# Reordering the vector engine's work around the last convolution tiles, the step-size bias and the first SGU projection

A Trainium2 kernel in raw Bass, reviewed for correctness before it was run.

## The reference

~~~python
import math
import jax, jax.numpy as jnp
from jax import lax
import numpy as np
D_MODEL = 1024
BATCH = 1
SEQ = 128
DEPTH = 2
DEC_BATCH = 1
DEC_SEQ = 256
PAST_LEN = 128
GRID_W = 64
N_EVEN = (DEPTH + 1) // 2
N_ODD = DEPTH // 2
N_MOD = 6
EPS = 1e-6
SSD_HEADDIM = 64
SSD_HEADS = D_MODEL // SSD_HEADDIM
D_SSD = SSD_HEADS * SSD_HEADDIM
SSD_GROUPS = 4
SSD_STATE = 128
SSD_CHUNK = 128
CONV_W = 5
CONV_CH = D_SSD + 2 * SSD_GROUPS * SSD_STATE
D_SGU = D_MODEL
SGU_GROUPS = 4
SGU_GDIM = D_SGU // SGU_GROUPS
SGU_CHUNK = 128
IN_COLS = D_SSD + CONV_CH + 2 * SSD_HEADS + 2 * D_SGU
MLA_HEADS = 8
Q_RANK = 384
KV_RANK = 256
QK_NOPE = 128
QK_ROPE = 64
V_HEAD = 128
QK_DIM = QK_NOPE + QK_ROPE
ROPE_AXIS = QK_ROPE // 2
ROPE_THETA = 10000.0
Q_BLOCK = 128
D_FF = 2816
N_EXPERTS = 8
TOP_K = 2
MOE_BLOCK = 128
kernel_name = 'hybrid_ssd_sgu_mla_dit_step'
def rms_norm(x):
    xf = x.astype(jnp.float32)
    return (xf * lax.rsqrt(jnp.mean(xf * xf, axis=-1, keepdims=True) + EPS)).astype(x.dtype)
def modulate(x, shift, scale):
    return rms_norm(x) * (1 + scale) + shift
def decay_matrix(cs):
    t = cs.shape[-1]
    lower = jnp.tril(jnp.ones((t, t), dtype=bool))
    return jnp.exp(jnp.where(lower, cs[..., :, None] - cs[..., None, :], -jnp.inf))
def ssd_scan(x, dt, a, bm, cm, init_state):
    f32 = jnp.float32
    b, l, h, p = x.shape
    nc = l // SSD_CHUNK
    hpg = h // SSD_GROUPS
    xc = (x.astype(f32) * dt[..., None]).reshape(b, nc, SSD_CHUNK, h, p)
    ac = jnp.moveaxis((dt * a).reshape(b, nc, SSD_CHUNK, h), 3, 1)
    a_cs = jnp.cumsum(ac, axis=-1)
    bc = bm.astype(f32).reshape(b, nc, SSD_CHUNK, SSD_GROUPS, SSD_STATE)
    cc = cm.astype(f32).reshape(b, nc, SSD_CHUNK, SSD_GROUPS, SSD_STATE)
    cb = jnp.repeat(jnp.einsum('bclgn,bcsgn->bcgls', cc, bc), hpg, axis=2)
    y_diag = jnp.einsum('bchls,bhcls,bcshp->bclhp', cb, decay_matrix(a_cs), xc)
    b_h = jnp.repeat(bc, hpg, axis=3)
    c_h = jnp.repeat(cc, hpg, axis=3)
    decay_to_end = jnp.exp(a_cs[..., -1:] - a_cs)
    chunk_states = jnp.einsum('bclhn,bhcl,bclhp->bchpn', b_h, decay_to_end, xc)
    chunk_states = jnp.concatenate([init_state.astype(f32)[:, None], chunk_states], axis=1)
    chunk_cs = jnp.cumsum(jnp.pad(a_cs[..., -1], ((0, 0), (0, 0), (1, 0))), axis=-1)
    states = jnp.einsum('bhzc,bchpn->bzhpn', decay_matrix(chunk_cs), chunk_states)
    y_off = jnp.einsum('bclhn,bchpn,bhcl->bclhp', c_h, states[:, :-1], jnp.exp(a_cs))
    y = (y_diag + y_off).reshape(b, l, h, p).astype(x.dtype)
    return y, states[:, -1].astype(init_state.dtype)
def centred_dwconv(x, w, bias):
    k = w.shape[0]
    pad = k // 2
    l = x.shape[1]
    xp = jnp.pad(x, ((0, 0), (pad, pad), (0, 0)))
    return sum(xp[:, i:i + l] * w[i] for i in range(k)) + bias
def spatial_gating(u, v, sgu_norm, w_sp, b_sp):
    b, l, _ = v.shape
    nc = l // SGU_CHUNK
    vb = (rms_norm(v) * sgu_norm).reshape(b, nc, SGU_CHUNK, SGU_GROUPS, SGU_GDIM)
    sv = jnp.einsum('gts,bcsgd->bctgd', w_sp, vb) + b_sp.T[:, :, None]
    return u * sv.reshape(b, l, D_SGU)
def ssd_sgu_mixer(h, init_state, w_in, conv_w, conv_b, dt_bias, a_log, d_skip, ssd_norm,
                  sgu_norm, w_sp, b_sp, w_out):
    b, l, _ = h.shape
    i1 = D_SSD
    i2 = i1 + CONV_CH
    i3 = i2 + 2 * SSD_HEADS
    i4 = i3 + D_SGU
    z, xbc, dt_raw, u, v = jnp.split(h @ w_in, [i1, i2, i3, i4], axis=-1)
    xbc = jax.nn.silu(centred_dwconv(xbc, conv_w, conv_b))
    xs, bm, cm = jnp.split(xbc, [D_SSD, D_SSD + SSD_GROUPS * SSD_STATE], axis=-1)
    xs = xs.reshape(b, l, SSD_HEADS, SSD_HEADDIM)
    bm = bm.reshape(b, l, SSD_GROUPS, SSD_STATE)
    cm = cm.reshape(b, l, SSD_GROUPS, SSD_STATE)
    dt = jax.nn.softplus(dt_raw.astype(jnp.float32).reshape(b, l, 2, SSD_HEADS) + dt_bias.astype(jnp.float32))
    a = -jnp.exp(a_log.astype(jnp.float32))
    y_f, s_f = ssd_scan(xs, dt[:, :, 0], a[0], bm, cm, init_state[:, 0])
    y_b, s_b = ssd_scan(xs[:, ::-1], dt[:, ::-1, 1], a[1], bm[:, ::-1], cm[:, ::-1], init_state[:, 1])
    y = y_f + y_b[:, ::-1] + xs * d_skip[:, None]
    y = rms_norm(y.reshape(b, l, D_SSD) * jax.nn.silu(z)) * ssd_norm
    y_sgu = spatial_gating(u, v, sgu_norm, w_sp, b_sp)
    out = jnp.concatenate([y, y_sgu], axis=-1) @ w_out
    return out, jnp.stack([s_f, s_b], axis=1)
def rope_rotate(x, ang):
    m = ang.shape[-1]
    cos = jnp.cos(ang)[:, None, :].astype(x.dtype)
    sin = jnp.sin(ang)[:, None, :].astype(x.dtype)
    x1, x2 = x[..., :m], x[..., m:]
    return jnp.concatenate([x1 * cos - x2 * sin, x1 * sin + x2 * cos], axis=-1)
def axial_rope(x):
    l = x.shape[1]
    rows = l // GRID_W
    row = jnp.repeat(jnp.arange(rows), GRID_W).astype(jnp.float32)
    col = jnp.tile(jnp.arange(GRID_W), rows).astype(jnp.float32)
    inv = ROPE_THETA ** (-jnp.arange(0, ROPE_AXIS, 2, dtype=jnp.float32) / ROPE_AXIS)
    xr = x[..., QK_NOPE:QK_NOPE + ROPE_AXIS]
    xc = x[..., QK_NOPE + ROPE_AXIS:]
    return jnp.concatenate([x[..., :QK_NOPE], rope_rotate(xr, row[:, None] * inv),
                            rope_rotate(xc, col[:, None] * inv)], axis=-1)
def mla_queries(h, w_dq, q_a_norm, w_uq, q_norm):
    b, l, _ = h.shape
    q = (rms_norm(h @ w_dq) * q_a_norm) @ w_uq
    return rms_norm(q.reshape(b, l, MLA_HEADS, QK_DIM)) * q_norm
def mla_compress_kv(h, w_dkv, kv_a_norm):
    kv_a = h @ w_dkv
    return rms_norm(kv_a[..., :KV_RANK]) * kv_a_norm, kv_a[..., KV_RANK:]
def mla_expand_kv(c_kv, k_pe, w_ukv, k_norm):
    b, l, _ = c_kv.shape
    kv = (c_kv @ w_ukv).reshape(b, l, MLA_HEADS, QK_NOPE + V_HEAD)
    k = jnp.concatenate([kv[..., :QK_NOPE],
                         jnp.broadcast_to(k_pe[:, :, None, :], (b, l, MLA_HEADS, QK_ROPE))], axis=-1)
    return rms_norm(k) * k_norm, kv[..., QK_NOPE:]
def attention(q, k, v):
    b, lq, h, dh = q.shape
    nb = lq // Q_BLOCK
    qb = jnp.moveaxis(q.reshape(b, nb, Q_BLOCK, h, dh), 1, 0)
    scale = dh ** -0.5
    def one_block(qi):
        s = jnp.einsum('bqhd,bkhd->bhqk', qi, k, preferred_element_type=jnp.float32) * scale
        p = jax.nn.softmax(s, axis=-1).astype(v.dtype)
        return jnp.einsum('bhqk,bkhd->bqhd', p, v)
    o = lax.map(one_block, qb)
    return jnp.moveaxis(o, 0, 1).reshape(b, lq, h, v.shape[-1])
def mla_output(o, w_o):
    b, l = o.shape[:2]
    return o.reshape(b, l, MLA_HEADS * V_HEAD) @ w_o
def swiglu(h, wg, wu, wd):
    return (jax.nn.silu(h @ wg) * (h @ wu)) @ wd
def moe_swiglu(h, w_router, wg, wu, wd):
    shp = h.shape
    t = h.reshape(-1, shp[-1])
    n_tok = t.shape[0]
    logits = jnp.einsum('td,de->te', t, w_router, preferred_element_type=jnp.float32)
    top_logit, top_e = lax.top_k(logits, TOP_K)
    gates = jax.nn.softmax(top_logit, axis=-1)
    n_assign = n_tok * TOP_K
    flat_e = top_e.reshape(-1)
    order = jnp.argsort(flat_e)
    e_sorted = flat_e[order]
    tok_sorted = order // TOP_K
    gate_sorted = gates.reshape(-1)[order]
    counts = jnp.bincount(flat_e, length=N_EXPERTS)
    padded = (counts + MOE_BLOCK - 1) // MOE_BLOCK * MOE_BLOCK
    pad_end = jnp.cumsum(padded)
    pad_start = pad_end - padded
    start = jnp.cumsum(counts) - counts
    dest = pad_start[e_sorted] + (jnp.arange(n_assign) - start[e_sorted])
    n_rows = -(-n_assign // MOE_BLOCK) * MOE_BLOCK + N_EXPERTS * MOE_BLOCK
    n_blocks = n_rows // MOE_BLOCK
    buf = jnp.zeros((n_rows, shp[-1]), t.dtype).at[dest].set(t[tok_sorted])
    block_e = jnp.minimum(jnp.searchsorted(pad_end, jnp.arange(n_blocks) * MOE_BLOCK, side='right'),
                          N_EXPERTS - 1)
    def expert_block(args):
        xb, e = args
        return (jax.nn.silu(xb @ wg[e]) * (xb @ wu[e])) @ wd[e]
    out = lax.map(expert_block, (buf.reshape(n_blocks, MOE_BLOCK, shp[-1]), block_e)).reshape(n_rows, shp[-1])
    y = jnp.zeros_like(t).at[tok_sorted].add(out[dest] * gate_sorted[:, None].astype(t.dtype))
    return y.reshape(shp)
def setup_inputs(seed: int = 0) -> dict:
    key = jax.random.key(seed)
    ks = iter(jax.random.split(key, 48))
    f32 = jnp.float32
    def nrm(shape, scale):
        return jax.random.normal(next(ks), shape, f32) * scale
    def gain(shape):
        return 1.0 + nrm(shape, 0.02)
    dt0 = jnp.exp(jax.random.uniform(next(ks), (N_EVEN, 2, SSD_HEADS), f32,
                                     minval=math.log(1e-3), maxval=math.log(1e-1)))
    dt_bias = dt0 + jnp.log(-jnp.expm1(-dt0))
    a_log = jnp.log(jax.random.uniform(next(ks), (N_EVEN, 2, SSD_HEADS), f32, minval=1.0, maxval=16.0))
    return {
        'x_prompt': nrm((BATCH, SEQ, D_MODEL), 1.0),
        'x_sample': nrm((DEC_BATCH, DEC_SEQ, D_MODEL), 1.0),
        'c': nrm((DEC_BATCH, D_MODEL), 1.0),
        'state_ssm': nrm((DEC_BATCH, N_EVEN, 2, SSD_HEADS, SSD_HEADDIM, SSD_STATE), 0.5),
        'cache_ckv': nrm((DEC_BATCH, N_ODD, PAST_LEN, KV_RANK), 1.0),
        'cache_kpe': nrm((DEC_BATCH, N_ODD, PAST_LEN, QK_ROPE), 1.0),
        'c_ctx': nrm((D_MODEL,), 1.0),
        'w_mod': nrm((DEPTH, D_MODEL, N_MOD * D_MODEL), 0.5 * D_MODEL ** -0.5),
        'b_mod': nrm((DEPTH, N_MOD * D_MODEL), 0.02),
        'w_in': nrm((N_EVEN, D_MODEL, IN_COLS), D_MODEL ** -0.5),
        'conv_w': nrm((N_EVEN, CONV_W, CONV_CH), CONV_W ** -0.5),
        'conv_b': nrm((N_EVEN, CONV_CH), 0.02),
        'dt_bias': dt_bias,
        'a_log': a_log,
        'd_skip': gain((N_EVEN, SSD_HEADS)),
        'ssd_norm': gain((N_EVEN, D_SSD)),
        'sgu_norm': gain((N_EVEN, D_SGU)),
        'w_sp': nrm((N_EVEN, SGU_GROUPS, SGU_CHUNK, SGU_CHUNK), SGU_CHUNK ** -0.5),
        'b_sp': gain((N_EVEN, SGU_GROUPS, SGU_CHUNK)),
        'w_out': nrm((N_EVEN, D_SSD + D_SGU, D_MODEL), (D_SSD + D_SGU) ** -0.5),
        'ffn_w_gate': nrm((N_EVEN, D_MODEL, D_FF), D_MODEL ** -0.5),
        'ffn_w_up': nrm((N_EVEN, D_MODEL, D_FF), D_MODEL ** -0.5),
        'ffn_w_down': nrm((N_EVEN, D_FF, D_MODEL), D_FF ** -0.5),
        'w_dq': nrm((N_ODD, D_MODEL, Q_RANK), D_MODEL ** -0.5),
        'q_a_norm': gain((N_ODD, Q_RANK)),
        'w_uq': nrm((N_ODD, Q_RANK, MLA_HEADS * QK_DIM), Q_RANK ** -0.5),
        'w_dkv': nrm((N_ODD, D_MODEL, KV_RANK + QK_ROPE), D_MODEL ** -0.5),
        'kv_a_norm': gain((N_ODD, KV_RANK)),
        'w_ukv': nrm((N_ODD, KV_RANK, MLA_HEADS * (QK_NOPE + V_HEAD)), KV_RANK ** -0.5),
        'q_norm': gain((N_ODD, QK_DIM)),
        'k_norm': gain((N_ODD, QK_DIM)),
        'w_o': nrm((N_ODD, MLA_HEADS * V_HEAD, D_MODEL), (MLA_HEADS * V_HEAD) ** -0.5),
        'router': nrm((N_ODD, D_MODEL, N_EXPERTS), D_MODEL ** -0.5),
        'moe_w_gate': nrm((N_ODD, N_EXPERTS, D_MODEL, D_FF), D_MODEL ** -0.5),
        'moe_w_up': nrm((N_ODD, N_EXPERTS, D_MODEL, D_FF), D_MODEL ** -0.5),
        'moe_w_down': nrm((N_ODD, N_EXPERTS, D_FF, D_MODEL), D_FF ** -0.5),
    }
def reference(x_prompt, x_sample, c, state_ssm, cache_ckv, cache_kpe, c_ctx, w_mod, b_mod,
              w_in, conv_w, conv_b, dt_bias, a_log, d_skip, ssd_norm, sgu_norm, w_sp, b_sp, w_out,
              ffn_w_gate, ffn_w_up, ffn_w_down,
              w_dq, q_a_norm, w_uq, w_dkv, kv_a_norm, w_ukv, q_norm, k_norm, w_o,
              router, moe_w_gate, moe_w_up, moe_w_down):
    xp, xs = x_prompt, x_sample
    silu_ctx = jax.nn.silu(c_ctx)
    silu_c = jax.nn.silu(c)
    new_ssm, new_ckv, new_kpe = [], [], []
    for i in range(DEPTH):
        j = i // 2
        mp = jnp.split(silu_ctx @ w_mod[i] + b_mod[i], N_MOD, axis=-1)
        ms = jnp.split((silu_c @ w_mod[i] + b_mod[i])[:, None, :], N_MOD, axis=-1)
        hp = modulate(xp, mp[0], mp[1])
        hs = modulate(xs, ms[0], ms[1])
        if i % 2 == 0:
            mix = (w_in[j], conv_w[j], conv_b[j], dt_bias[j], a_log[j], d_skip[j], ssd_norm[j],
                   sgu_norm[j], w_sp[j], b_sp[j], w_out[j])
            zero_state = jnp.zeros((xp.shape[0], 2, SSD_HEADS, SSD_HEADDIM, SSD_STATE), xp.dtype)
            op, ctx_state = ssd_sgu_mixer(hp, zero_state, *mix)
            os_, _ = ssd_sgu_mixer(hs, state_ssm[:, j], *mix)
            new_ssm.append(ctx_state)
        else:
            qp = mla_queries(hp, w_dq[j], q_a_norm[j], w_uq[j], q_norm[j])
            ckv_p, kpe_p = mla_compress_kv(hp, w_dkv[j], kv_a_norm[j])
            kp, vp = mla_expand_kv(ckv_p, kpe_p, w_ukv[j], k_norm[j])
            op = mla_output(attention(qp, kp, vp), w_o[j])
            new_ckv.append(ckv_p)
            new_kpe.append(kpe_p)
            qs = axial_rope(mla_queries(hs, w_dq[j], q_a_norm[j], w_uq[j], q_norm[j]))
            ckv_s, kpe_s = mla_compress_kv(hs, w_dkv[j], kv_a_norm[j])
            ks_, vs_ = mla_expand_kv(ckv_s, kpe_s, w_ukv[j], k_norm[j])
            kc, vc = mla_expand_kv(cache_ckv[:, j], cache_kpe[:, j], w_ukv[j], k_norm[j])
            os_ = mla_output(attention(qs, jnp.concatenate([kc, axial_rope(ks_)], axis=1),
                                       jnp.concatenate([vc, vs_], axis=1)), w_o[j])
        xp = xp + mp[2] * op
        xs = xs + ms[2] * os_
        hp = modulate(xp, mp[3], mp[4])
        hs = modulate(xs, ms[3], ms[4])
        if i % 2 == 0:
            fp = swiglu(hp, ffn_w_gate[j], ffn_w_up[j], ffn_w_down[j])
            fs = swiglu(hs, ffn_w_gate[j], ffn_w_up[j], ffn_w_down[j])
        else:
            fp = moe_swiglu(hp, router[j], moe_w_gate[j], moe_w_up[j], moe_w_down[j])
            fs = moe_swiglu(hs, router[j], moe_w_gate[j], moe_w_up[j], moe_w_down[j])
        xp = xp + mp[5] * fp
        xs = xs + ms[5] * fs
    new_state_ssm = jnp.stack(new_ssm, axis=1)
    new_cache_ckv = jnp.stack(new_ckv, axis=1)
    new_cache_kpe = jnp.stack(new_kpe, axis=1)
    return (xp, xs, new_state_ssm, new_cache_ckv, new_cache_kpe)
_drawn_inputs = setup_inputs
def setup_inputs(seed=0):
    import zlib
    import numpy as np
    out = dict(_drawn_inputs(seed))
    spreads = {}
    factors = {'cache_ckv': 2.901,
     'cache_kpe': 6.518,
     'd_skip': 8.0,
     'ssd_norm': 8.0,
     'sgu_norm': 8.0,
     'b_sp': 8.0,
     'q_a_norm': 8.0,
     'kv_a_norm': 2.783,
     'q_norm': 8.0,
     'k_norm': 8.0}
    for name, (base, spread) in spreads.items():
        noise = np.random.default_rng([zlib.crc32(name.encode()), seed]).standard_normal(out[name].shape)
        drawn = base * np.exp(spread * noise) if base else spread * noise
        out[name] = __import__('jax').numpy.asarray(drawn.astype(out[name].dtype))
    for name, factor in factors.items():
        out[name] = (out[name] * factor).astype(out[name].dtype)
    return out
~~~

## The kernel before

This version passed the check below.

Parts that the change does not touch are left out, as marked.

~~~python
from collections import namedtuple
from contextlib import ExitStack
import numpy as np
import concourse.bass as bass
from concourse import mybir
F32 = mybir.dt.float32
I32 = mybir.dt.int32
U32 = mybir.dt.uint32
ACT = mybir.ActivationFunctionType
ALU = mybir.AluOpType
AXX = mybir.AxisListType.X
P = 128
D = 1024
KT = D // P
NT = 3
TOK = NT * P
LAT = 2 * P
EPS = 1e-6
NMOD = 6 * KT
HEADS, HD, GROUPS, STATE = 16, 64, 4, 128
HPG = HEADS // GROUPS
CCT = 16
CW = 5
PAD = CW // 2
RAW = PAD + P + PAD + LAT + PAD
CVW = RAW - 2 * PAD
TOK0 = [0, P + PAD, 2 * P + PAD]
SGRP, SGD = 4, 256
MH, QR, KVR, NOPE, ROPE, VH = 8, 384, 256, 128, 64, 128
QK = NOPE + ROPE
KTILES = 4
FF = 2816
FT = FF // P
NDN = FT // 2
NE = 8
GRID_W = 64
RING = 4
SLOT = 4096
BANKS = 8
G_OF = [2, 3, 4, 5, 6, 8, 12]
WIDTHS = [32 * g for g in G_OF]
NPIECE, PGROUPS = 3, 4
NGROUP = NPIECE * PGROUPS
QD = D // 4
HTOK = 192
PAIRS = 11
NW = len(WIDTHS) - 1
MRING = 14
MSLOT = 2048
NJ = [256, 256, 192]
ROWS = 2 * TOK
MOST = [12, 4, 12, 6, 12, 5, 8, 4]
NP = [-(-m // PGROUPS) for m in MOST]
UNITS = [-(-m // 2) for m in MOST]
NOROW = 16384.0
NLATE = NGROUP - PGROUPS
SPARSE = [0, 2, 4, 6]
Halves = namedtuple("Halves", "name half last w x w_sums x_sums first out mid ends gated junk")
LIKELY = [192, 64, 160, 64, 128, 96, 96, 96]
PAGE = 256
HEAD_SLOT = {64: 0, 96: 16, 128: 48, 160: 80, 192: 112, 256: 164, 384: 48}
GU = [(2 * j, 2) for j in range(10)] + [(20, 1), (21, 1)]
GU_LAST = [f0 + n - 1 for f0, n in GU]
DN = [(dp, fh) for dp in range(4) for fh in range(2)]
FH = FT // 2
def constants():
# ... lines 67 to 78 left out
    return np.concatenate([eye, upper, lower, np.ones((P, P), np.float32),
                           lower - eye, upper - eye]
                          + tabs + [np.stack([(i % 32 == s) for s in range(32)] + [32 * g + i % 32 for g in range(PGROUPS)], axis=1).astype(np.float32),
                             np.tile(8.0 ** np.arange(NE), (P, 1)).astype(np.float32),
                             np.tile(np.arange(P), (P, 1)).astype(np.float32),
# ... lines 84 to 87 left out
def hybrid_trunk(nc, x_prompt, x_sample, c, state_ssm, cache_ckv, cache_kpe, c_ctx, w_mod, b_mod,
# ... lines 89 to 93 left out
    with ctx:
        def sb(name, shape, dt=F32):
            return ctx.enter_context(nc.sbuf_tensor(name, shape, dt))
        def sem(name):
            return ctx.enter_context(nc.semaphore(name))
        ring = sb("ring", [P, RING, SLOT])
        X = sb("X", [P, NT, D])
        HTXN = sb("HTXN", [P, 2 * KT * TOK])
        HT = HTXN[:, 0:KT * TOK].rearrange("p (k t) -> p k t", k=KT)
        XN = HTXN[:, KT * TOK:].rearrange("p (t d) -> p t d", t=NT)
        consts_np = constants()
        CST = sb("CST", [P, consts_np.shape[1]])
# ... lines 106 to 118 left out
        GB = sb("GB", [P, 2, D])
# ... lines 120 to 123 left out
        MOE_ARENA = 14592
        ARENA_SLOTS = 6
        ARENA = MOE_ARENA + ARENA_SLOTS * MSLOT
# ... lines 127 to 138 left out
        rows = arena[:, keep_at + 1792:keep_at + 1792 + 80 + 2 * QK + KVR]
        dtb_r, alog_r, dsk_r = rows[:, 0:32], rows[:, 32:64], rows[:, 64:80]
        qn_r, kn_r, kvn_r = rows[:, 80:80 + QK], rows[:, 80 + QK:80 + 2 * QK], rows[:, 80 + 2 * QK:]
        def lay(sizes):
# ... lines 143 to 149 left out
        CV = cv_a.rearrange("p (c t) -> p c t", c=CCT)
# ... lines 151 to 153 left out
        Z, U, V = (a.rearrange("p (t d) -> p t d", t=NT) for a in (z_a, u_a, v_a))
        XS = V
        BT = bt_a.rearrange("p (t n) -> p t n", t=NT)
        W = w_a.rearrange("p (b n) -> p b n", b=2)
        EW = w_a[:, 0:1024].rearrange("p (b n) -> p b n", b=2)
        CD = w_a[:, 1024:2048].rearrange("p (b n) -> p b n", b=2)
        steps_of = [sgn_r, mrow.rearrange("p b n -> p (b n)")]
        PROJ_AT = {"v": CCT * CVW + 4 * RAW + 2 * NT * D, "u": CCT * CVW + 4 * RAW + NT * D}
# ... lines 162 to 168 left out
        Y = XN
        cst = cv_a[:, 0:2048].rearrange("p (d i n) -> p d i n", d=2, i=KT)
        off = cv_a[:, 2048:3072].rearrange("p (b n) -> p b n", b=2)
        YT = cv_a[:, 0:2 * KT * TOK].rearrange("p (k t) -> p k t", k=2 * KT)
# ... lines 173 to 180 left out
        DSUM = FH * P
# ... lines 182 to 189 left out
        def half_stages(part):
# ... lines 191 to 194 left out
            OSUM, OX = KT * P, KT * HTOK
# ... lines 196 to 213 left out
        VV = v4_a.rearrange("p (k n) -> p k n", k=KTILES)
# ... lines 215 to 219 left out
        KQN = kq_v[:, :, 0:D].rearrange("p b (h n) -> p b h n", h=MH)
        KQR = kq_v[:, :, D:].rearrange("p b (h n) -> p b h n", h=MH)
# ... lines 222 to 231 left out
        PR = kq_a[:, 0:4 * TOK].rearrange("p (b n) -> p b n", b=4)
        PT = [xn_a[:, 768 * n:768 * n + 768].rearrange("p (k q) -> p k q", k=3) for n in range(4)]
# ... lines 234 to 236 left out
        OT = HT
# ... lines 238 to 252 left out
        PS = yt_a[:, 0:NT * P].rearrange("p (t s) -> p t s", t=NT)
# ... lines 254 to 259 left out
        small = sb("small", [P, 8 * 96])
        dtx, dtu, dtw, dtv, dtA, csn, tot, ecs = (small[:, 96 * n:96 * (n + 1)] for n in range(8))
        den = dtw
        etot = dtv
# ... lines 264 to 294 left out
        BANK2 = [ctx.enter_context(nc.psum_tensor(f"banks{n}", [P, 1024], F32)) for n in range(BANKS // 2)]
        PSUM = [BANK2[b // 2][:, 512 * (b % 2):512 * (b % 2) + 512] for b in range(BANKS)]
# ... lines 297 to 302 left out
        chunk_used, w_used = sems("chunk_used", "w_used")
        x_loaded, const_loaded, small_loaded, prow_loaded, wsp_loaded, st_loaded, cache_loaded = sems(
            "x_loaded", "const_loaded", "small_loaded", "prow_loaded", "wsp_loaded", "st_loaded", "cache_loaded")
        banks_zero, = sems("banks_zero")
        state_out, kv_out, y_out = sems("state_out", "kv_out", "y_out")
# ... lines 308 to 335 left out
        MOD_ORDER = [0, 2, 1, 3]
        MOD_GROUP = {"scan": [(0, j) for j in range(4, 10)],
# ... lines 338 to 340 left out
        MOD_READY = {(0, 2): 2, (0, 5): 3, (1, 2): 4, (1, 5): 5}
        SCAN_MODS = {0: 4, 1: 5, 2: 6, 4: 7, 6: 8, 8: 9}
        PROJ = [("v", 0), ("v", 1), ("u", 0), ("u", 1)]
# ... lines 344 to 394 left out
        STATIC = len(chunks)
# ... lines 396 to 410 left out
        FED = (CCT - 4) // 2
# ... lines 412 to 444 left out
        TOKEN_BANKS = give_banks()
# ... lines 446 to 462 left out
        LAST = NE - 1
        MOE_CHUNKS = ([("gu", j, k) for j in range(3) for k in range(KT)]
                      + [("d", j, cp) for j in range(3) for cp in range(NJ[j] // 64)])
        PER = len(MOE_CHUNKS)
# ... lines 467 to 479 left out
        ACT_TURNS = [(j, u, e) for e in range(NE) for j in range(3) for u in units_in_order(e)]
        X_TURNS = [(i, e) for e in range(NE) for i in range(NP[e])]
# ... lines 482 to 489 left out
        TILES = [("k", 3), ("k", 0), ("k", 1), ("k", 2), ("q", 0), ("q", 1), ("q", 2)]
        HEAD_TILES = [(2 * hp + hh, t) for hp in range(MH // 2) for t in (1, 2) for hh in range(2)]
        HEAD_PAIRS = len(HEAD_TILES) // 2
        GATE_ROWS = {1: [(0, 0, 3), (0, 1, 0)], 2: [(1, 0, 0)], 3: [(1, 1, 3)]}
        CTX_OUT = {3: [(0, 0, 3)], 4: [(0, 3, 5)], 5: [(0, 5, 8)], 6: [(1, 0, 2)], 7: [(1, 2, 5)], 8: [(1, 5, 8)]}
        TURNS = [(t, g) for t in range(NT) for g in range(GROUPS)]
        w_release, sq_at = {}, {}
        ROOTS = ([("n", 0), "v", ("y", 0), ("y", 1), ("y", 2), ("n", 1), ("n", 2), ("kq", 0), "ckv", "qa"]
                 + [("kq", i) for i in range(1, 7)] + [("n", 3, t) for t in range(NT)])
        PARTED_NORMS = (1, 2)
# ... lines 500 to 503 left out
        x_rows = nc.dram_tensor("expert_rows", [2 * ROWS + TOK, D], F32, kind="Internal").ap()
        y_rows = nc.dram_tensor("expert_out", [2 * ROWS + TOK, D], F32, kind="Internal").ap()
# ... lines 506 to 514 left out
        def _(pe):
# ... lines 516 to 698 left out
            for j in range(1, 4):
# ... lines 700 to 707 left out
                if j == 2:
                    pe.wait_ge(small_loaded, 16 * 15)
                    bank, full = fill("dt_lanes")
                    for k in range(KT):
# ... lines 712 to 714 left out
            pe.wait_ge(*drained("dt_lanes"))
            bank, full = fill("dt")
            for t in range(NT):
                last = mm(bank[:, 32 * t:32 * t + 32], dt_lanes[:, t * P:(t + 1) * P], pick, start=True, stop=True)
# ... lines 719 to 1284 left out
            ORDER = [2, 1, 0, 3, 4, 5, 6]
            BODIES = [(e, v) for e in range(NE) for v in ORDER if v == 0 or G_OF[v - 1] < MOST[e]]
# ... lines 1287 to 1316 left out
        def _(act):
# ... lines 1318 to 1431 left out
            modulated(0, 0, 0, (1,), 1)
            for out, src in ((dtb_r, dt_bias.rearrange("a d h -> a (d h)")), (alog_r, a_log.rearrange("a d h -> a (d h)")),
                             (dsk_r, d_skip), (qn_r, q_norm), (kn_r, k_norm), (kvn_r, kv_a_norm), (sgn_r, sgu_norm)):
                act.dma_start(out, src.to_broadcast([P, src.shape[1]])).then_inc(small_loaded, 16)
            for col, norm in enumerate((k_norm, q_norm)):
                act.dma_start(gcol[:, col:col + 1], norm[0, 0:NOPE].rearrange("(p o) -> p o", o=1)).then_inc(small_loaded, 16)
                for half in range(2):
                    act.dma_start(gcol[64 * half:64 * half + 64, 2 + col:3 + col],
                                  norm[0, NOPE:].rearrange("(p o) -> p o", o=1)).then_inc(small_loaded, 16)
            act.dma_start(wdt[:, :, :], win[:, :, 3072:3104]).then_inc(small_loaded, 16)
            act.dma_start(wrt[:, :, :], kmaj(router[0])).then_inc(small_loaded, 16)
            def conv_silu(ct):
                act.wait_ge(conv_done, ct + 1)
                act_fn(CV[:, ct, :], CV[:, ct, :], ACT.Silu).then_inc(cv_ready, 1)
            act.wait_ge(raw_zero, 1)
            for ct in range(4):
# ... lines 1448 to 1450 left out
                if ct == 3:
                    evacuate("wsp", [(wspT[:, :, :].rearrange("p g t -> p (g t)"), bank_of("wsp")[:, :])])
            for n in range(FED):
                act.wait_ge(*filled(("xplain", n)))
                if n >= 2:
# ... lines 1456 to 1467 left out
                for ct in (2 * n, 2 * n + 1):
                    conv_silu(ct)
            for ct in range(2 * FED, CCT):
                conv_silu(ct)
            act.wait_ge(dt_arg, 1)
            act_fn(dtu, dtw, ACT.Exp).then_inc(dt_exp, 1)
            act.wait_ge(small_loaded, 16 * 15)
            act_fn(aexp, alog_r, ACT.Exp).then_inc(dt_exp, 1)
            act.wait_ge(dt_w, 1)
            act_fn(dtv, dtw, ACT.Ln).then_inc(dt_ln, 1)
            def projected(n):
                label = PROJ[n]
                name, j = label
# ... lines 1481 to 1484 left out
                copy(proj_first[:, n % 2, :], bank_of((label, "plain"))[:, 0:256]).then_inc(proj_copied, 1)
            projected(0)
            projected(1)
            for t in range(NT):
                for j in range(2):
# ... lines 1490 to 1492 left out
            root("v", NT)
            projected(2)
            projected(3)
            for t in range(NT):
                evacuate(("xs", t, 0), [(XS[:, t, 0:512], bank_of(("xs", t, 0))[:, :])])
# ... lines 1498 to 1584 left out
            def expanded(i):
# ... lines 1586 to 1590 left out
                if kind == "k":
                    if t == 3:
                        act.wait_ge(cache_loaded, 32)
                    else:
                        act.wait_ge(ckv_ready, 3)
                    copy(KQR[:, i % 2, :, :], kpe[:, t, :].unsqueeze(1).broadcast_to([P, MH, ROPE])).then_inc(kpe_ready, 1)
                    act.wait_ge(kpe_ready, i + 1)
                for j in range(4):
# ... lines 1599 to 1722 left out
        def _(dve):
# ... lines 1724 to 1759 left out
            def add_bias(layer, j):
                label = ("mc", layer, j)
                dve.wait_ge(*filled(label))
                v.tensor_tensor(modT[:, layer, 4 * j:4 * j + 4, :], bank_of(label)[:, 0:8].rearrange("p (m s) -> p m s", s=2),
                                bmodc[:, layer, 4 * j:4 * j + 4].unsqueeze(2).broadcast_to([P, 4, 2]), ALU.add).then_inc(drained(label)[0], 1)
            def add_group_bias(name, scales, ready):
                label, n = ("mc", name), 0
                dve.wait_ge(*filled(label))
                for layer in range(2):
                    js = [j for l, j in MOD_GROUP[name] if l == layer]
                    for m in range(4 if js else 0):
                        at = modT[:, layer, 4 * js[0] + m:4 * (js[-1] + 1):4, :]
                        last = v.tensor_tensor(at, bank_of(label)[:, 32 * m + 2 * n:32 * m + 2 * (n + len(js))].rearrange("p (j s) -> p j s", s=2),
                                               bmodc[:, layer, 4 * js[0] + m:4 * (js[-1] + 1):4].unsqueeze(2).broadcast_to([P, len(js), 2]), ALU.add)
                    n += len(js)
                last.then_inc(drained(label)[0], 1)
# ... lines 1776 to 1805 left out
            def halves_combined(st, n):
# ... lines 1807 to 1814 left out
                then(v.tensor_tensor(st.ends.rearrange("p (b t) -> p b t", b=2), both[:, 0:TOK].rearrange("p (b t) -> p b t", b=2),
                                     st.mid.unsqueeze(1).broadcast_to([P, 2, HTOK]), ALU.add))
                v.tensor_tensor(out[:, 3 * HTOK:], st.ends[:, HTOK:], both[:, 0:HTOK], ALU.add).then_inc(drained((st.name + "both", n))[0], 1)
                dve.wait_ge(*filled((st.name + "ends", n)))
                v.tensor_tensor(out[:, HTOK:3 * HTOK], st.ends, bank_of((st.name + "ends", n))[:, 0:TOK], ALU.add).then_inc(drained((st.name + "ends", n))[0], 1)
            def halves_gated(st, n, which):
                out = st.out[:, n % 2, :]
                dve.wait_ge(*drained((st.name + "both", n)))
                dve.wait_ge(*drained((st.name + "ends", n)))
                if n > 0:
                    dve.wait_ge(*filled((st.name + "T", n - 1, 1)))
                v.tensor_scalar(st.gated[:, 1, P:], out[:, TOK + P:], modT[:, 0, which * KT + 2 * n + 1, 1:2], None, ALU.mult).then_inc(dve_gated[st.name], 1)
            def halves_added(st, n, norm):
                for t in range(NT):
                    label = (st.name + "T", n, t // 2)
                    dve.wait_ge(*filled(label))
                    x = X[:, t, 2 * P * n:2 * P * n + 2 * P]
                    last = v.tensor_tensor(x, x, bank_of(label)[:, 2 * P * (t % 2):2 * P * (t % 2) + 2 * P], ALU.add)
                    if n == 3:
                        last.then_inc(x_updated, 1)
                        dve.wait_ge(x_updated, NT * norm + t + 1)
                        last = dve.nop()
                    if t > 0:
                        last.then_inc(drained(label)[0], 1)
            for b in range(BANKS):
                last = v.memset(PSUM[b][:, :], 0.0)
            last.then_inc(banks_zero, 1)
            v.memset(svz[:, :, :], 0.0).then_inc(svz_zero, 1)
            v.memset(raw_a, 0.0).then_inc(raw_zero, 1)
            dve.wait_ge(*filled("col"))
            v.tensor_copy(colT[:, 0, :], bank_of("col")[:, 0:112])
            v.tensor_copy(colT[:, 1, 0:111], bank_of("col")[:, 112:223]).then_inc(drained("col")[0], 1)
            dve.wait_ge(*drained("col"))
            normalise(0)
            def first_scales(js, half):
                for j in js:
                    add_bias(0, j)
                for j in js:
                    dve.wait_ge(*drained(("mc", 0, j)))
                sc = modT[:, 0, KT + 4 * half:KT + 4 * half + 4, :]
                return v.tensor_scalar(sc, sc, 1.0, None, ALU.add)
            first_scales((0, 2), 0).then_inc(mod_half, 1)
            dve.wait_ge(mod_half, 1)
            modulated(0, 0, 0, (1,), 0)
            first_scales((1, 3), 1).then_inc(mod_ready, 1)
            dve.wait_ge(mod_ready, 1)
            modulated(0, 0, 0, (0, 2))
            for t in range(NT):
                for half in range(2):
                    dve.wait_ge(*drained(("nt", 0, t, half)))
            halves_of_tokens(fed)
            def convolved(ct):
                if ct < 4:
                    dve.wait_ge(*drained(("xbc", ct, "p")))
                else:
                    dve.wait_ge(raw_filled, ct - 3)
                o = CV[:, ct, :]
                then(v.tensor_scalar(o, raw[:, ct % 4, 0:CVW], convw[:, 0, ct:ct + 1], convb[:, ct:ct + 1], ALU.mult, ALU.add))
                for i in range(1, CW):
                    ins = v.scalar_tensor_tensor(o, raw[:, ct % 4, i:i + CVW], convw[:, i, ct:ct + 1], o, ALU.mult, ALU.add)
                    if i < CW - 1:
                        then(ins)
                    else:
                        ins.then_inc(conv_done, 1)
            def tile_sums_made():
                a11, a12, a21, a22 = (HT[:, 4 * k:4 * k + 4, t * P:(t + 1) * P] for t in (1, 2) for k in range(2))
                s1, s2, s3, s4 = tile_sums
                step = note(v.tensor_tensor(s1, a21, a22, ALU.add))
                v.tensor_tensor(s3, a11, a21, ALU.subtract)
                dve.wait_ge(dve_step, step)
                step = note(v.tensor_tensor(s2, s1, a11, ALU.subtract))
                dve.wait_ge(dve_step, step)
                v.tensor_tensor(s4, a12, s2, ALU.subtract).then_inc(tiles_summed, 1)
            def projected(n):
                label = PROJ[n]
                name, j = label
                to, at = (V if name == "v" else U), PROJ_AT[name] + D + 512 * j + 256
                first = proj_first[:, n % 2, :]
                dve.wait_ge(proj_copied, n + 1)
                v.tensor_tensor(to[:, 1, 512 * j:512 * j + 256], first, bank_of((label, "plain"))[:, 256:512], ALU.add).then_inc(drained((label, "plain"))[0], 1)
                dve.wait_ge(*filled((label, "mid")))
                v.tensor_tensor(proj_mid, first, bank_of((label, "mid"))[:, 0:256], ALU.add).then_inc(drained((label, "mid"))[0], 1)
                dve.wait_ge(*drained((label, "mid")))
                dve.wait_ge(*filled((label, "both")))
                both = bank_of((label, "both"))
                then(v.tensor_tensor(proj_ends, both[:, :].rearrange("p (b n) -> p b n", b=2), proj_mid.unsqueeze(1).broadcast_to([P, 2, 256]), ALU.add))
                v.tensor_tensor(to[:, 2, 512 * j + 256:512 * j + 512], proj_ends[:, 1], both[:, 0:256], ALU.add).then_inc(drained((label, "both"))[0], 1)
                dve.wait_ge(*filled((label, "ends")))
                v.tensor_tensor(arena[:, at:at + 1536].rearrange("p (b n) -> p b n", b=2)[:, :, 0:256], proj_ends,
                                bank_of((label, "ends"))[:, :].rearrange("p (b n) -> p b n", b=2), ALU.add).then_inc(drained((label, "ends"))[0], 1)
                dve.wait_ge(*drained((label, "ends")))
            for ct in range(4):
                convolved(ct)
            for n in range(FED + 1):
                if n < FED:
                    if n >= 2:
                        dve.wait_ge(raw_filled, 2 * n - 2)
                    halves_combined(fed, n)
                if n == FED - 2:
                    tile_sums_made()
                if n > 0:
                    convolved(2 + 2 * n)
                    convolved(3 + 2 * n)
            dve.wait_ge(small_loaded, 16 * 15)
            dve.wait_ge(*filled("dt"))
            v.tensor_tensor(dtx.rearrange("p (t n) -> p t n", t=NT), bank_of("dt")[:, 0:96].rearrange("p (t n) -> p t n", t=NT),
                            dtb_r.unsqueeze(1).broadcast_to([P, NT, 32]), ALU.add).then_inc(drained("dt")[0], 1)
            dve.wait_ge(*drained("dt"))
            then(v.tensor_scalar(dtw, dtx, -1.0, None, ALU.mult))
            v.tensor_tensor(dtw, dtw, dtx, ALU.min).then_inc(dt_arg, 1)
            dve.wait_ge(dt_exp, 1)
            v.tensor_scalar(dtw, dtu, 1.0, None, ALU.add).then_inc(dt_w, 1)
            dve.wait_ge(dt_ln, 1)
            then(v.tensor_scalar(dtw, dtw, -1.0, None, ALU.add))
            then(v.tensor_scalar(dtA, dtw, 0.0, None, ALU.is_equal))
            then(v.tensor_tensor(dtA, dtA, dtu, ALU.mult))
            then(v.tensor_scalar(dtw, dtw, 2.0 ** -24, None, ALU.max))
            then(v.reciprocal(dtw, dtw))
            then(v.tensor_tensor(dtw, dtw, dtu, ALU.mult))
            then(v.tensor_tensor(dtv, dtv, dtw, ALU.mult))
            then(v.tensor_tensor(dtv, dtv, dtA, ALU.add))
            v.scalar_tensor_tensor(dtt, dtx, 0.0, dtv, ALU.max, ALU.add).then_inc(dt_ready, 1)
            dve.wait_ge(dt_ready, 1)
            dve.wait_ge(dt_exp, 2)
            v.scalar_tensor_tensor(dtA.rearrange("p (t n) -> p t n", t=NT), dtt.rearrange("p (t n) -> p t n", t=NT), -1.0,
                                   aexp.unsqueeze(1).broadcast_to([P, NT, 32]), ALU.mult, ALU.mult).then_inc(dta_ready, 1)
            projected(0)
            projected(1)
            dve.wait_ge(sq_done, sq_at["v"])
            r = inverse_root("v", NT, D)
            for t in range(NT):
                v.scalar_tensor_tensor(V[:, t, :], V[:, t, :], r[:, t:t + 1], sgn_r, ALU.mult, ALU.mult).then_inc(vn_ready, 1)
            projected(2)
            projected(3)
            for j in range(2):
                for what in ("plain", "both", "ends"):
                    dve.wait_ge(*drained((("u", j), what)))
            for t in range(NT):
                for half in range(2):
                    label = ("sg", t, half)
                    dve.wait_ge(*filled(label))
                    dve.wait_ge(*drained((("u", half), "whole")))
                    for g in range(2):
                        gg = 2 * half + g
                        uu = U[:, t, gg * SGD:(gg + 1) * SGD]
                        last = v.scalar_tensor_tensor(uu, bank_of(label)[:, g * SGD:(g + 1) * SGD], bspc[:, gg:gg + 1], uu, ALU.add, ALU.mult)
                    last.then_inc(drained(label)[0], 1)
            for t in range(NT):
                dve.wait_ge(*filled(("xs", t, 1)))
                v.tensor_copy(XS[:, t, 512:1024], bank_of(("xs", t, 1))[:, :]).then_inc(drained(("xs", t, 1))[0], 1)
            dve.wait_ge(*filled("cs"))
            v.tensor_scalar(csn, bank_of("cs")[:, 0:96], -1.0, None, ALU.mult).then_inc(cs_ready, 1)
            v.tensor_copy(tot, bank_of("cs")[:, 96:192]).then_inc(drained("cs")[0], 1)
            dve.wait_ge(*drained("cs"))
            dve.wait_ge(cs_ready, 1)
            v.tensor_tensor(den, tot, csn, ALU.add).then_inc(end_ready, 1)
            for n, (to, tri_) in enumerate(((cb_f, upper), (cb_b, lower))):
                for t in range(NT):
                    label = ("cb", t)
                    dve.wait_ge(*filled(("cb", t if n == 0 else NT - 1)))
                    last = v.tensor_tensor(to[:, t, :, :], bank_of(label)[:, :].rearrange("p (g l) -> p g l", g=GROUPS),
                                           tri_.unsqueeze(1).broadcast_to([P, GROUPS, P]), ALU.mult)
                    if n == 1:
                        last.then_inc(drained(label)[0], 1)
            for t in range(NT):
                dve.wait_ge(*drained(("xs", t, 0)))
                dve.wait_ge(*drained(("xs", t, 1)))
                v.tensor_tensor(Y[:, t, :].rearrange("p (h d) -> p h d", h=HEADS), XS[:, t, :].rearrange("p (h d) -> p h d", h=HEADS),
                                dsk_r.unsqueeze(2).broadcast_to([P, HEADS, HD]), ALU.mult).then_inc(y_begun, 1)
            dve.wait_ge(y_begun, NT)
            def add_state_output(t, d, halves_=(0, 1)):
                for half in halves_:
                    label = ("off", t, d, half)
                    dve.wait_ge(*filled(label))
                    o = off[:, half, :]
                    e8_ = ecs[:, 32 * t + 16 * d + 8 * half:32 * t + 16 * d + 8 * half + 8]
                    v.tensor_tensor(o.rearrange("p (h d) -> p h d", h=8), bank_of(label)[:, :].rearrange("p (h d) -> p h d", h=8),
                                    e8_.unsqueeze(2).broadcast_to([P, 8, HD]), ALU.mult).then_inc(drained(label)[0], 1)
                    dve.wait_ge(*drained(label))
                    y = Y[:, t, 512 * half:512 * half + 512]
                    then(v.tensor_tensor(y, y, o, ALU.add))
            dve.wait_ge(ex_ready, 3)
            add_state_output(1, 0)
            add_state_output(2, 1)
            for d in range(2):
                dve.wait_ge(*filled(("own", d, 0)))
                dve.wait_ge(*filled(("own", d, 1)))
                s3 = stT[:, d, :].rearrange("p (h d) -> p h d", h=HEADS)
                o = 32 * (1 + d) + 16 * d
                then(v.tensor_tensor(s3, s3, etot[:, o:o + 16].unsqueeze(2).broadcast_to([P, HEADS, HD]), ALU.mult))
                for half in range(2):
                    s2 = stT[:, d, 512 * half:512 * half + 512]
                    v.tensor_tensor(s2, s2, bank_of(("own", d, half))[:, :], ALU.add).then_inc(drained(("own", d, half))[0], 1)
                dve.wait_ge(*drained(("own", d, 0)))
                dve.wait_ge(*drained(("own", d, 1)))
                dve.nop().then_inc(st_upd, 1)
            cd_step = {}
            def add_cb_dt(i):
                t, g = TURNS[i]
                dve.wait_ge(cd_ready, i + 1)
                for h in range(HPG):
                    col = 32 * t + 16 + HPG * g + h
                    cd = CD[:, i % 2, h * P:(h + 1) * P]
                    last = v.scalar_tensor_tensor(cd, cb_b[:, t, g, :], dtt[:, col:col + 1], cd, ALU.mult, ALU.add)
                cd_step[i] = note(last)
            def scan_weights(i):
                dve.wait_ge(*drained(("sc", i)))
                dve.wait_ge(dve_step, cd_step[i])
                v.tensor_tensor(EW[:, i % 2, :], EW[:, i % 2, :], CD[:, i % 2, :], ALU.mult).then_inc(wm_ready, 1)
            def add_scan(t, half):
                label = ("y", t, half)
                dve.wait_ge(*filled(label))
                y = Y[:, t, 512 * half:512 * half + 512]
                v.tensor_tensor(y, y, bank_of(label)[:, :], ALU.add).then_inc(drained(label)[0], 1)
                if half == 1:
                    dve.wait_ge(*drained(("y", t, 0)))
                    dve.wait_ge(*drained(label))
# ... lines 2032 to 2094 left out
            def combine(n):
# ... lines 2096 to 2104 left out
                then(v.tensor_tensor(ends.rearrange("p (b t) -> p b t", b=2), both[:, 0:TOK].rearrange("p (b t) -> p b t", b=2),
                                     mid.unsqueeze(1).broadcast_to([P, 2, HTOK]), ALU.add))
                v.tensor_tensor(out[:, 3 * HTOK:], ends[:, HTOK:], both[:, 0:HTOK], ALU.add).then_inc(drained(("both", n))[0], 1)
                v.tensor_tensor(out[:, HTOK:3 * HTOK], ends, bank_of(("ends", n))[:, 0:TOK], ALU.add).then_inc(drained(("ends", n))[0], 1)
# ... lines 2109 to 2154 left out
            def head_norm(i):
# ... lines 2156 to 2161 left out
                r = inverse_root(("kq", i), MH, QK)
                r8 = r[:, 0:MH].unsqueeze(2)
                v.tensor_tensor(KQN[:, b, :, :], KQN[:, b, :, :], r8.broadcast_to([P, MH, NOPE]), ALU.mult)
                last = v.tensor_tensor(KQR[:, b, :, :], KQR[:, b, :, :], r8.broadcast_to([P, MH, ROPE]), ALU.mult)
# ... lines 2166 to 2170 left out
                x1, x2 = pe_[:, :, :, 0, :], pe_[:, :, :, 1, :]
                turn = [turns[kind == "q"][t - 1][:, n].unsqueeze(1).broadcast_to([P, MH, 2, 16]) for n in range(4)]
                v.tensor_tensor(rt[:, 0], x1, turn[0], ALU.mult)
                v.tensor_tensor(rt[:, 1], x2, turn[1], ALU.mult)
# ... lines 2175 to 2208 left out
            def context_maximum(b):
                dve.wait_ge(*filled(("c", b)))
                bank = bank_of(("c", b))[:, :].rearrange("p (h n) -> p h n", h=4)
                then(v.tensor_reduce(ctx_max[:, b], bank, AXX, ALU.max))
                v.tensor_tensor(ctx_pr[:, b], bank, ctx_max[:, b].unsqueeze(2).broadcast_to([P, 4, P]), ALU.subtract).then_inc(drained(("c", b))[0], 1)
            def context_weights(b):
                dve.wait_ge(ctx_exp, b + 1)
                then(v.tensor_reduce(ctx_sum[:, b], ctx_pr[:, b], AXX, ALU.add))
                then(v.reciprocal(ctx_sum[:, b], ctx_sum[:, b]))
                v.tensor_tensor(ctx_pr[:, b], ctx_pr[:, b], ctx_sum[:, b].unsqueeze(2).broadcast_to([P, 4, P]), ALU.mult).then_inc(ctx_ready, 1)
            def maximum(n):
                dve.wait_ge(*filled(("s", n)))
# ... lines 2221 to 2321 left out
            def other(a):
                return a.unsqueeze(1).broadcast_to([P, NE, NE])
            def own(a):
                return a.unsqueeze(2).broadcast_to([P, NE, NE])
            then(v.scalar_tensor_tensor(key[:, 1:8], cnt[:, 1:8], float(NE), iota[:, 1:8], ALU.mult, ALU.subtract))
            then(v.tensor_tensor(versus, other(key), own(key), ALU.is_gt))
# ... lines 2328 to 2338 left out
            then(v.tensor_reduce(cnt_at, versus, AXX, ALU.add))
            then(v.tensor_tensor(versus[:, :, 0:NW], cnt_at.unsqueeze(2).broadcast_to([P, NE, NW]),
                                 limits.unsqueeze(1).broadcast_to([P, NE, NW]), ALU.is_gt))
            then(v.tensor_reduce(vsum, versus[:, :, 0:NW], AXX, ALU.add))
            then(v.tensor_tensor(tmp8, vsum, pow8, ALU.mult))
# ... lines 2344 to 2348 left out
            then(v.tensor_reduce(base, versus, AXX, ALU.add))
            then(v.tensor_tensor(rank_at, rank[:, :, 0:8], base.unsqueeze(1).broadcast_to([P, NT, NE]), ALU.add))
            then(v.tensor_tensor(pick8, oh1, rank_at, ALU.mult))
            then(v.tensor_reduce(dest[:, 0, :], pick8, AXX, ALU.add))
# ... lines 2353 to 2383 left out
            def by_place(a):
                return a[:, 0:NE:2].unsqueeze(2).broadcast_to([P, 4, NLATE])
            def late_groups(a):
                return a.unsqueeze(1).broadcast_to([P, 4, NLATE])
            def rows_left():
                v.tensor_scalar(base_line, base_at[:, 0:NE:2], float(PGROUPS), None, ALU.mult)
                then(v.tensor_tensor(beyond_count, late_groups(late_row), by_place(cnt_at), ALU.is_ge))
                then(v.tensor_tensor(first_line, late_groups(late_line), base_line.unsqueeze(2).broadcast_to([P, 4, NLATE]), ALU.add))
                then(v.scalar_tensor_tensor(line_write, beyond_count, skip_write, first_line, ALU.mult, ALU.add))
                v.tensor_copy(line[:, :], line_write.rearrange("p e g -> p (e g)")).then_inc(line_ready, 1)
# ... lines 2394 to 2448 left out
            for s in range(2):
                v.tensor_tensor(y_gated[s], by_group(moe_banks_of(("y", 0), LAST), PGROUPS, QD),
                                gate_q[:, s, :].unsqueeze(1).broadcast_to([P, PGROUPS, QD]), ALU.mult).then_inc(y_gated_ready, 1)
            dve.wait_ge(x_updated, 3 * NT + 4 * NT)
            for t in range(NT):
# ... lines 2454 to 2459 left out
        def _(pool):
# ... lines 2461 to 2463 left out
            def over(a):
                return a.unsqueeze(2).broadcast_to([P, HEADS, HD])
            def dt_a_steps(i):
                t, g = TURNS[i]
                a = dtA.rearrange("p (t d h) -> p t d h", t=NT, d=2)[:, t, :, HPG * g:HPG * g + HPG]
                g_.tensor_tensor(steps_of[i % 2].rearrange("p (d h l) -> p d h l", d=2, h=HPG),
                                 CST[:, P:3 * P].rearrange("p (d l) -> p d l", d=2).unsqueeze(2).broadcast_to([P, 2, HPG, P]),
                                 a.unsqueeze(3).broadcast_to([P, 2, HPG, P]), ALU.mult).then_inc(r_ready, 1)
            def dt_a_backward(i):
                t, g = TURNS[i]
                pool.wait_ge(*filled(("sc", i - 2)))
                a = dtA[:, 32 * t + 16 + HPG * g:32 * t + 16 + HPG * g + HPG]
                g_.tensor_tensor(steps_of[i % 2][:, 512:1024].rearrange("p (h l) -> p h l", h=HPG),
                                 lower.unsqueeze(1).broadcast_to([P, HPG, P]),
                                 a.unsqueeze(2).broadcast_to([P, HPG, P]), ALU.mult).then_inc(r_ready, 1)
            def x_dt_decay(t, d):
                o = 32 * t + 16 * d
                g_.tensor_tensor(by_head(W[:, d, :]), by_head(XS[:, t, :]), over(den[:, o:o + 16]), ALU.mult).then_inc(xde_ready, 1)
            steps = 0
            for n in range(FED):
                label = ("xbc", 1 + n // 2)
                pool.wait_ge(ring_full[where[label][0]], where[label][1])
# ... lines 2486 to 2496 left out
            for n, label in enumerate(PROJ):
# ... lines 2498 to 2501 left out
                if n == 1:
                    pool.wait_ge(raw_filled, 2 * FED)
                if n >= 2:
                    pool.wait_ge(*filled((PROJ[n - 2], "ends")))
# ... lines 2506 to 2709 left out
_INS = ['x_prompt', 'x_sample', 'c', 'state_ssm', 'cache_ckv', 'cache_kpe', 'c_ctx', 'w_mod', 'b_mod',
# ... lines 2711 to 2713 left out
_OUTS = [((1, 128, 1024), 'float32'), ((1, 256, 1024), 'float32'), ((1, 1, 2, 16, 64, 128), 'float32'),
         ((1, 1, 128, 256), 'float32'), ((1, 1, 128, 64), 'float32')]
def kernel(**inputs):
# ... lines 2717 to 2722 left out
    for name in _INS:
        a = _np.ascontiguousarray(inputs[name])
        arrays[f"in_{name}_dram"] = a
        args.append(nc.dram_tensor(f"in_{name}_dram", a.shape, _mybir.dt.from_np(a.dtype), kind="ExternalInput").ap())
    for i, (shape, dtype) in enumerate(_OUTS):
        dt = _mybir.dt.from_np(_np.dtype(dtype))
        args.append(nc.dram_tensor(f"out_{i}_dram", shape, dt, kind="ExternalOutput").ap())
    hybrid_trunk(nc, *args)
# ... lines 2731 to 2733 left out
~~~

## The change

The vector engine's tail of the convolution stage is rearranged so that PSUM results already waiting are consumed sooner. The step-size bias add becomes a helper, `steps_biased()`. It and the first SGU projection's combination, `projected(0)`, are issued between the last two convolution tiles. This frees the `dt` bank and the first projection's banks earlier, and overlaps that work with the wait for the last raw tile. The softplus chain and `projected(1)` follow as before.

~~~diff
--- before.py
+++ after.py
@@ -1902,8 +1902,13 @@
                 dve.wait_ge(*filled((label, "ends")))
                 v.tensor_tensor(arena[:, at:at + 1536].rearrange("p (b n) -> p b n", b=2)[:, :, 0:256], proj_ends,
                                 bank_of((label, "ends"))[:, :].rearrange("p (b n) -> p b n", b=2), ALU.add).then_inc(drained((label, "ends"))[0], 1)
                 dve.wait_ge(*drained((label, "ends")))
+            def steps_biased():
+                dve.wait_ge(small_loaded, 16 * 15)
+                dve.wait_ge(*filled("dt"))
+                v.tensor_tensor(dtx.rearrange("p (t n) -> p t n", t=NT), bank_of("dt")[:, 0:96].rearrange("p (t n) -> p t n", t=NT),
+                                dtb_r.unsqueeze(1).broadcast_to([P, NT, 32]), ALU.add).then_inc(drained("dt")[0], 1)
             for ct in range(4):
                 convolved(ct)
             for n in range(FED + 1):
                 if n < FED:
@@ -1913,13 +1918,12 @@
                 if n == FED - 2:
                     tile_sums_made()
                 if n > 0:
                     convolved(2 + 2 * n)
+                    if n == FED:
+                        steps_biased()
+                        projected(0)
                     convolved(3 + 2 * n)
-            dve.wait_ge(small_loaded, 16 * 15)
-            dve.wait_ge(*filled("dt"))
-            v.tensor_tensor(dtx.rearrange("p (t n) -> p t n", t=NT), bank_of("dt")[:, 0:96].rearrange("p (t n) -> p t n", t=NT),
-                            dtb_r.unsqueeze(1).broadcast_to([P, NT, 32]), ALU.add).then_inc(drained("dt")[0], 1)
             dve.wait_ge(*drained("dt"))
             then(v.tensor_scalar(dtw, dtx, -1.0, None, ALU.mult))
             v.tensor_tensor(dtw, dtw, dtx, ALU.min).then_inc(dt_arg, 1)
             dve.wait_ge(dt_exp, 1)
@@ -1937,9 +1941,8 @@
             dve.wait_ge(dt_ready, 1)
             dve.wait_ge(dt_exp, 2)
             v.scalar_tensor_tensor(dtA.rearrange("p (t n) -> p t n", t=NT), dtt.rearrange("p (t n) -> p t n", t=NT), -1.0,
                                    aexp.unsqueeze(1).broadcast_to([P, NT, 32]), ALU.mult, ALU.mult).then_inc(dta_ready, 1)
-            projected(0)
             projected(1)
             dve.wait_ge(sq_done, sq_at["v"])
             r = inverse_root("v", NT, D)
             for t in range(NT):
~~~

## The check

The check is the build for the chip, then a run in the instruction-level simulator with its race detector on. The run must end, and the outputs must be finite and agree with the reference within bounds. The ways it can end:

A. it passes
B. a data race: two accesses to the same memory (SBUF, PSUM or DRAM) that nothing orders, a PSUM bank conflict among them
C. a semaphore race: a wait that different increments can meet, or an increment or clear that is not ordered with a wait and can change what the wait sees
D. deadlock or hang: instructions wait on each other for ever, whether the build finds the cycle, the simulator stops, or the run times out
E. NaN or inf turns up in an output or on the way
F. wrong values: finite, but they differ from the reference by more than the check allows
G. a read of memory that was never written or still holds another tile's data, or an access out of bounds
H. the build refuses the kernel: no space, an operand or instruction that the hardware rules do not allow, or a check of the builder such as low-precision accumulation
I. the chip stops the program with an error

## The review, before the run

**Order across VectorE and ScalarE (least trusted).** `FED = (CCT - 4) // 2 = 6`. VectorE's loop therefore runs n = 0..6, and its last trip handles tiles 14 and 15. After the change that trip is: `convolved(14)`, `steps_biased()`, `projected(0)`, `convolved(15)`.

VectorE's `projected(0)` opens with `dve.wait_ge(proj_copied, n + 1)`, so it needs `proj_copied >= 1`. The visible increment is ScalarE's, in its own `projected(n)`: `copy(proj_first[:, n % 2, :], ...).then_inc(proj_copied, 1)`. The diff does not touch the ScalarE block, so its order is the old one:

1. `for ct in range(2 * FED, CCT): conv_silu(ct)`, which is tiles 12 to 15.
2. `act.wait_ge(dt_arg, 1)`, then the Exp instructions.
3. `act.wait_ge(dt_w, 1)`, then the Ln.
4. `projected(0)`.

`conv_silu(15)` waits for `conv_done >= 16`. Each `convolved` call gives one increment, on its last tap. The calls are 4 before the loop and 2 in each of 6 trips, 16 in all, so the target needs every one of them. When VectorE reaches `projected(0)`, tiles 0 to 14 are issued and `conv_done` can reach only 15. The sixteenth increment sits behind VectorE's wait on `proj_copied`.

ScalarE waits for `conv_done` 16 and VectorE waits for `proj_copied` 1. Each engine runs its stream in order, so neither wait can be met.

**A second cycle behind the first.** Moving `projected(0)` after `convolved(15)` would not be enough. ScalarE's `projected(0)` also stands behind `dt_arg >= 1` and `dt_w >= 1`. VectorE raises both in the softplus chain, which now comes after its `projected(0)`. The old code put `projected(0)` after the whole chain, matching ScalarE. An early `projected(0)` on VectorE needs the ScalarE copy moved before `conv_silu(15)` and before the `dt_arg` wait.

**Could another engine break the cycle?** `proj_copied` is a handshake on `proj_first`, and the PSUM reader that raises it is ScalarE. GpSimd cannot read PSUM, so it cannot make that copy. TensorE filling `(label, "plain")` early does not help, because ScalarE has not reached the copy.

**`steps_biased()` alone.** It keeps its waits, `small_loaded` at 16 * 15 and `filled("dt")`. TensorE fills `dt` after `dt_lanes` drains, and by this trip VectorE has issued all six `halves_combined`. The `small_loaded` DMAs are issued on ScalarE's queue well before the convolutions. The add still increments `drained("dt")` once, and `dve.wait_ge(*drained("dt"))` still stands before `dtx` is read. Moving this helper alone looks safe.

**Buffers.** `PROJ_AT` puts V and U beyond `CCT * CVW + 4 * RAW`. The early projection writes therefore do not land in CV or in the raw tile that `convolved(15)` still reads. `proj_first[:, n % 2]` keeps its two slots. The location of `proj_mid` and `proj_ends` is hidden, but execution never reaches their writes.

**Counts, shapes and numerics.** `projected(0)` is still called once and `projected(1)` keeps its place, so totals are unchanged. No operand, dtype, access pattern or arithmetic differs. Nothing new reads unwritten memory, and no instruction form is new to the build.

**What happens first.** The run proceeds through tile 14 and the bias add. VectorE then stops on `proj_copied` at 0. ScalarE applies SiLU up to tile 14 and stops on `conv_done` at 15. The remaining engines run until they need one of these two. The Trainium skill's "Debugging Trainium Hangs" page names an unsatisfiable set of semaphore waits as a kernel-level cause of hangs, and this is one. No wrong value can appear in the outputs first, because the run never ends.

A 1%, B 1%, C 1%, D 95%, E 0%, F 1%, G 0%, H 1%, I 0%.

Forecast: D.

## The result

The version deadlocked.

~~~text
DeadlockException: Deadlock detected!
simulate(): machine quiescent with 53 timeline(s) still parked — deadlock:
  core 0 I-44140: parked on SemWait { wait: SyncWait { sync_type: semaphore, id: 160, ant_name: Some("conv_done"), wait_mode: sem_ge_imm, wait_value: Some(16), wait_reg: None }, receive_overhead_ns: 8 }
  core 0 I-44142: parked on DeviceAcquire { device: Engine { engine: Activation, component: WAIT_STAGE }, role: OTHER, parts: DeviceParts { mask: 65535, mode: 0 } }
  core 0 I-44144: parked on DeviceAcquire { device: Engine { engine: Activation, component: WAIT_STAGE }, role: OTHER, parts: DeviceParts { mask: 65535, mode: 0 } }
  core 0 I-44146: parked on DeviceAcquire { device: Engine { engine: Activation, component: WAIT_STAGE }, role: OTHER, parts: DeviceParts { mask: 65535, mode: 0 } }
  core 0 I-44148: parked on DeviceAcquire { device: Engine { engine: Activation, component: WAIT_STAGE }, role: OTHER, parts: DeviceParts { mask: 65535, mode: 0 } }
  core 0 I-44150: parked on DeviceAcquire { device: Engine { engine: Activation, component: WAIT_STAGE }, role: OTHER, parts: DeviceParts { mask: 65535, mode: 0 } }
  core 0 I-44152: parked on DeviceAcquire { device: Engine { engine: Activation, component: WAIT_STAGE }, role: OTHER, parts: DeviceParts { mask: 65535, mode: 0 } }
  core 0 I-44154: parked on DeviceAcquire { device: Engine { engine: Activation, component: WAIT_STAGE }, role: OTHER, parts: DeviceParts { mask: 65535, mode: 0 } }
  core 0 I-44157: parked on DeviceAcquire { device: Engine { engine: Activation, component: WAIT_STAGE }, role: OTHER, parts: DeviceParts { mask: 65535, mode: 0 } }
  core 0 I-45675: parked on SemWait { wait: SyncWait { sync_type: semaphore, id: 205, ant_name: Some("proj_copied"), wait_mode: sem_ge_imm, wait_value: Some(1), wait_reg: None }, receive_overhead_ns: 7 }
  core 0 I-45677: parked on DeviceAcquire { device: Engine { engine: DVE, component: WAIT_STAGE }, role: OTHER, parts: DeviceParts { mask: 65535, mode: 0 } }
  core 0 I-45679: parked on DeviceAcquire { device: Engine { engine: DVE, component: WAIT_STAGE }, role: OTHER, parts: DeviceParts { mask: 65535, mode: 0 } }
  core 0 I-47950: parked on SemWait { wait: SyncWait { sync_type: semaphore, id: 123, ant_name: Some("bank_full5"), wait_mode: sem_ge_imm, wait_value: Some(7), wait_reg: None }, receive_overhead_ns: 35 }
  core 0 I-47952: parked on DeviceAcquire { device: Engine { engine: Pool, component: WAIT_STAGE }, role: OTHER, parts: DeviceParts { mask: 65535, mode: 0 } }
[cut]
~~~

## The repair

A later version passed the same check. Against the failing version:

~~~diff
--- before.py
+++ after.py
@@ -1461,35 +1461,35 @@
                 for d in range(2):
                     ct = 4 + 2 * n + d
                     act.wait_ge(conv_done, ct - 3)
                     copy(raw[:, ct % 4, PAD:PAD + P], out[:, d, 0:P])
                     copy(raw[:, ct % 4, 2 * PAD + P:2 * PAD + P + LAT], out[:, d, P:]).then_inc(raw_filled, 1)
                 if n == 3:
                     evacuate("dt_lanes", [(dt_lanes, bank_of("dt_lanes")[:, 0:TOK])])
                 for ct in (2 * n, 2 * n + 1):
                     conv_silu(ct)
-            for ct in range(2 * FED, CCT):
-                conv_silu(ct)
-            act.wait_ge(dt_arg, 1)
-            act_fn(dtu, dtw, ACT.Exp).then_inc(dt_exp, 1)
-            act.wait_ge(small_loaded, 16 * 15)
-            act_fn(aexp, alog_r, ACT.Exp).then_inc(dt_exp, 1)
-            act.wait_ge(dt_w, 1)
-            act_fn(dtv, dtw, ACT.Ln).then_inc(dt_ln, 1)
             def projected(n):
                 label = PROJ[n]
                 name, j = label
                 evacuate((label, "whole"), [((V if name == "v" else U)[:, 0, 512 * j:512 * j + 512], bank_of((label, "whole"))[:, :])])
                 act.wait_ge(*filled((label, "plain")))
                 if n >= 2:
                     act.wait_ge(*drained((PROJ[n - 2], "mid")))
                 copy(proj_first[:, n % 2, :], bank_of((label, "plain"))[:, 0:256]).then_inc(proj_copied, 1)
             projected(0)
+            for ct in range(2 * FED, CCT):
+                conv_silu(ct)
+            act.wait_ge(dt_arg, 1)
+            act_fn(dtu, dtw, ACT.Exp).then_inc(dt_exp, 1)
+            act.wait_ge(small_loaded, 16 * 15)
+            act_fn(aexp, alog_r, ACT.Exp).then_inc(dt_exp, 1)
+            act.wait_ge(dt_w, 1)
+            act_fn(dtv, dtw, ACT.Ln).then_inc(dt_ln, 1)
             projected(1)
             for t in range(NT):
                 for j in range(2):
                     for what in (("whole",) if t == 0 else ("plain", "both", "ends")):
                         act.wait_ge(*drained((("v", j), what)))
                 square_sum("v", t, V[:, t, :], U[:, t, :])
             root("v", NT)
             projected(2)
             projected(3)
~~~

## Which parts matter

Each of these was run through the same check:

- only the part of the repair at lines 1470 to 1477 (from `for ct in range(2 * FED, CCT):`) of the failing version: deadlocked, as before
- only the part of the repair at lines 1487 to 1487 (from `projected(1)`) of the failing version: deadlocked, as before

## Why

The fault is one call moved on VectorE, with no matching move on ScalarE. The change placed `projected(0)` between `convolved(2 + 2 * n)` and `convolved(3 + 2 * n)` in the trip where `n == FED`. `FED` is (16 − 4) // 2 = 6, so that trip handles tiles 14 and 15.

**VectorE, in code order**
1. `convolved(14)`, which gives `conv_done` its fifteenth increment. There are four calls before the loop and two in each of the trips n = 1 to 5, then this one.
2. `steps_biased()`.
3. `projected(0)`, whose first wait is `dve.wait_ge(proj_copied, n + 1)`, that is 1.
4. `convolved(15)`, which holds the sixteenth `conv_done` increment.
5. The softplus chain, which raises `dt_arg` and `dt_w`.

**ScalarE, in code order (failing version)**
1. The `FED` loop. Its highest `conv_done` value in the lines shown is 12, both from `act.wait_ge(conv_done, ct - 3)` at ct = 15 and from `conv_silu(11)`.
2. `conv_silu(12)` to `conv_silu(15)`. The last waits for `ct + 1` = 16.
3. The waits on `dt_arg` and `dt_w`, with their activations.
4. `projected(0)`, which holds the first `proj_copied` increment.

VectorE's step 3 waits for ScalarE's step 4. That stands behind ScalarE's step 2, which waits for VectorE's step 4, and that stands behind VectorE's step 3.

The message shows both ends: one timeline parked on `conv_done` with `wait_value: Some(16)`, and one on `proj_copied` with `wait_value: Some(1)`. In the code shown only `conv_silu(15)` asks for 16. The timelines parked on the Activation and DVE `WAIT_STAGE` are queued behind these two waits.

A second cycle lies behind the first. Even with tile 15 done, ScalarE would stop at `act.wait_ge(dt_arg, 1)` before its copy. VectorE raises `dt_arg` only after its own `projected(0)`.

**The repair** leaves VectorE alone. It moves the block from `for ct in range(2 * FED, CCT):` to the Ln from above ScalarE's `projected(0)` to below it. The copy into `proj_first` then no longer stands behind `conv_silu(15)` or the `dt_arg` and `dt_w` waits; in the code shown it follows the `FED` loop and waits for TensorE's fills. None of the `conv_done` values up to 12 depends on VectorE's `projected(0)`. So `proj_copied` reaches 1, VectorE goes on to `convolved(15)`, and `conv_done` reaches 16. The `dt_arg` cycle goes with the same move. This cures the ordering; no wait is dropped or weakened.

**The two parts** are halves of that one move, and each alone deadlocked.
- Lines 1470 to 1477 alone delete the block without putting it back. By the code, VectorE would then find no visible increment of `dt_exp` for `dve.wait_ge(dt_exp, 1)`.
- Line 1487 alone adds a second copy of the block. The original still stands before `projected(0)`, so the first cycle remains.

The messages of these runs are not printed, so where they stopped is read from the code.

**Not involved:** `steps_biased()` and its place between the tiles. They stay in the passing version; VectorE's early `projected(0)` stays there too, now matched by ScalarE's order. An alternative is to return VectorE's `projected(0)` to its old place after the `dta_ready` increment and keep `steps_biased()` (not run).

**Not settled:** what the wait on `bank_full5` at 7, printed just before a Pool timeline, belongs to. The bank map is left out and the message is cut, though a stall downstream of the cycle would look like this.

## On a chip

Yes, the chip would hang: each engine runs its own instruction stream and meets the others only through semaphores, and here two streams each wait for an increment that the other holds further on. This rests on the order of the code and on the Trainium skill's "Trainium Architecture — The Big Picture" page; no chip run is shown.

## The review in hindsight

The forecast was right, and the deciding step was to list ScalarE's untouched stream beside VectorE's new one. It counted sixteen `conv_done` increments, put the last one behind VectorE's `proj_copied` wait, and found ScalarE's copy behind `conv_silu(15)`. The tool then printed exactly those two values, 16 and 1.

The review also named the second cycle through `dt_arg`, and said the early call needs "the ScalarE copy moved before `conv_silu(15)` and before the `dt_arg` wait". The repair does that, going further up to stand before `conv_silu(12)`. Its view that `steps_biased()` alone is safe was not run alone, but the passing version keeps that helper where the change put it.

## What to carry to other kernels

When a call that waits on another engine is moved earlier in one engine's stream, write out the other engine's stream up to the matching increment. Then look for any wait there that is met only by work now standing behind the moved call. Check every wait on that path, since here `conv_done` and `dt_arg` each closed a cycle by themselves in the code. Total counts do not show this fault: all increments were still present, only out of reach.
